# A change to a kernel

A Trainium2 kernel in Tile. Each change is traced through the code before it is run; then its result is given, and at the end why.

## The inputs

From the reference program:

~~~python
D_MODEL = 1024
BATCH = 1
SEQ = 1024
DEPTH = 1
CHUNK = 64
N_META = 16
EPS = 1e-6
POOL_GROUPS = 4
POOL_WINDOWS = (2, 4, 8, 16)
POOL_WIDTH = D_MODEL // 4
POOL_GDIM = POOL_WIDTH // POOL_GROUPS
CONV_WIDTH = D_MODEL // 4
CONV_KSIZE = 31
FOX_HEADS = 8
FOX_HEAD_DIM = 64
FOX_WIDTH = FOX_HEADS * FOX_HEAD_DIM
Q_BLOCK = 128
N_BRANCH = 3
IN_SPLITS = (POOL_WIDTH, CONV_WIDTH, CONV_WIDTH, FOX_WIDTH, FOX_WIDTH, FOX_WIDTH, FOX_HEADS, N_BRANCH * D_MODEL)
N_IN = sum(IN_SPLITS)
N_GROUPS = 4
EXPERTS_PER_GROUP = 4
N_EXPERTS = N_GROUPS * EXPERTS_PER_GROUP
TOP_K = 2
EXPERT_HIDDEN = D_MODEL // 4
MAX_STREAM_OFFSET = 4096
D_RNN = D_MODEL
LRU_BLOCK_W = 256
LRU_BLOCKS = D_RNN // LRU_BLOCK_W
CONV_W = 4
LRU_C = 8.0
MLA_HEADS = 16
V_HEAD = D_MODEL // MLA_HEADS
QK_NOPE = 64
QK_ROPE = 32
QK_HEAD = QK_NOPE + QK_ROPE
Q_LORA = 768
KV_LORA = 256
ROPE_THETA = 10000.0
N_BRANCH_2 = 2
IN_SPLITS_2 = (D_RNN, D_RNN, Q_LORA, KV_LORA, QK_ROPE, N_BRANCH_2 * D_MODEL)
def setup_inputs(seed=0):
    out = dict(first_inputs(seed))
    for name, value in second_inputs(seed + 1).items():
        if name != "x":
            out[name + "_2"] = value
    return out
def setup_inputs(seed=0):
    import zlib
    import numpy as np
    out = dict(_drawn_inputs(seed))
    spreads = {}
    factors = {'router_g_b': 3.791,
     'router_e_b': 6.258,
     'lru_ba_2': 54.642,
     'lru_bx_2': 33.655,
     'q_a_g_2': 4.033,
     'kv_a_g_2': 3.708,
     'q_norm_g_2': 4.871,
     'k_norm_g_2': 4.809,
     'router_group_b_2': 17.303,
     'router_expert_b_2': 13.926}
    for name, (base, spread) in spreads.items():
        noise = np.random.default_rng([zlib.crc32(name.encode()), seed]).standard_normal(out[name].shape)
        drawn = base * np.exp(spread * noise) if base else spread * noise
        out[name] = __import__('jax').numpy.asarray(drawn.astype(out[name].dtype))
    for name, factor in factors.items():
        out[name] = (out[name] * factor).astype(out[name].dtype)
    return out
~~~

## The kernel

This version passes the check below. Parts that the changes do not touch are left out, as marked.

~~~python
from contextlib import ExitStack
import numpy as np
import concourse.bass as bass
import concourse.tile as tile
from concourse import mybir
from concourse._compat import with_exitstack
F32 = mybir.dt.float32
F32R = mybir.dt.float32r
BF = mybir.dt.bfloat16
I32 = mybir.dt.int32
AF = mybir.ActivationFunctionType
OP = mybir.AluOpType
AX = mybir.AxisListType
PSUM = bass.MemoryType.PSUM
DRAM = bass.MemoryType.DRAM
T = 1024
D = 1024
NM = 16
NT = 8
# ... lines 20 to 25 stand in the diff
        nc = self.nc = tc.nc
        self.te, self.ve, self.ac, self.gp, self.sy = nc.tensor, nc.vector, nc.scalar, nc.gpsimd, nc.sync
        ent = ctx.enter_context
        self.cst = ent(tc.tile_pool(name="cst", bufs=1))
        self.slab = ent(tc.tile_pool(name="slab", bufs=1))
        self.psp = ent(tc.tile_pool(name="psp", bufs=8, space=PSUM))
        self.dr = ent(tc.tile_pool(name="dr", bufs=1, space=DRAM))
        ent(tc.manual_schedule())
        self.wq, self.wi, self.wdma, self.wspl = [], 0, 0, 0
        self.wstage, self.wready = {}, {}
        self.LD, self.LS = 3, 1
        self.nsm = 0
# ... lines 38 to 44 stand in the diff
        self.nsm += 1
        return self.cst.tile(shape, dt, name=name or f"c{self.nsm}")
    def s(self, n, dt=F32, tag="sm", bufs=12):
        return self.slab.tile([128, n], dt, name=f"{tag}{n}", tag=f"{tag}{n}", bufs=bufs)
    def d(self, shape, dt, name):
        return self.dr.tile(shape, dt, name=name)
# ... lines 51 to 53 left out
    def w_add(self, loads, n, eng=None, split=True):
        self.wq.append((loads, n, eng, split))
    def w_emit(self, i):
        loads, n, eng, split = self.wq[i]
        st = self.t()
        for dst, src in loads:
# ... lines 60 to 65 left out
        loads, n, eng, split = self.wq[i]
# ... lines 67 to 81 left out
    def w(self):
        self.w_ahead()
        r = self.wready.pop(self.wi)
        self.wi += 1
        return r
# ... lines 87 to 89 left out
    def mm(self, out, lhsT, rhs, start, stop):
        self.te.matmul(out, lhsT, rhs, start=start, stop=stop)
    def consts(self):
        ve, gp, A = self.ve, self.gp, self.A
        jp = self.h(I32)
        gp.iota(jp[:, :128], pattern=[[1, 128]], base=0, channel_multiplier=-1)
        self.idn = self.c([128, 128])
# ... lines 97 to 103 left out
        self.mT1 = self.c([128, 256], BF)
        ve.memset(self.mT1[:, :128], NEG)
        ve.tensor_scalar(self.mT1[:, 128:], jp[:, :128], 0.0, NEG, op0=OP.is_lt, op1=OP.mult)
        self.mQ1 = self.c([128, 128], BF)
        ve.tensor_scalar(self.mQ1, jp[:, :128], 0.0, NEG, op0=OP.is_gt, op1=OP.mult)
        self.mT2 = self.c([128, 256], BF)
# ... lines 110 to 112 left out
        self.mQ2 = self.c([128, 128], BF)
# ... lines 114 to 116 left out
        gp.iota(self.io, pattern=[[1, 128]], base=0, channel_multiplier=0, allow_small_or_imprecise_dtypes=True)
        self.pcol = self.c([128, 1])
        gp.iota(self.pcol, pattern=[[1, 1]], base=0, channel_multiplier=1, allow_small_or_imprecise_dtypes=True)
        self.tid = self.c([128, 16])
        gp.iota(self.tid, pattern=[[1, 8], [0, 2]], base=0, channel_multiplier=0,
                allow_small_or_imprecise_dtypes=True)
        self.one16 = self.c([128, 16, 2])
        ve.memset(self.one16, 0.0)
        self.zero16 = self.c([128, 16, 2])
# ... lines 126 to 128 left out
        for half in range(2):
# ... lines 130 to 137 left out
        self.ones1 = self.c([128, 2])
# ... lines 139 to 143 left out
    def bcast(self, ap, n, tl=None):
        r = self.c([128, n]) if tl is None else tl
        self.gp.dma_start(r[:, :n], bass.AP(tensor=ap.tensor, offset=ap.offset, ap=[[0, 128], [1, n]]))
        return r
    def rstd(self, ss, n, width, rows=128):
        ve = self.ve
# ... lines 150 to 163 left out
    def to_T(self, xs, half, g, uh, ul):
        for k in range(8):
            ps = self.p()
            for i in range(4):
                self.te.transpose(ps[:, i * 128:(i + 1) * 128], xs[i][:, k * 128:(k + 1) * 128], self.idn)
            sl = slice(half * 512, half * 512 + 512)
# ... lines 170 to 176 stand in the diff
        for k in range(nk):
            ks = slice(k * 128, k * 128 + 128)
            for w, us in ((wh, ((uh, 0), (ul, 1))), (wl, ((uh, 0),))):
                for u, j in us:
                    f = k == 0 and w is wh and j == 0
                    e = k == nk - 1 and w is wl
                    self.mm(pa, w[:, ks], u[k][:, 0:512], f, e)
# ... lines 184 to 196 stand in the diff
                ch.append((b1, min(b2, end), b1))
            if end > b2:
                ch.append((b2, end, end - 256))
            for j, (c0, c1, s0) in enumerate(ch):
                n = max(c1 - s0, 256)
                ps = self.p()
                last = j == len(ch) - 1
                self.mm(ps[:, :n], qA[:KM, i * 128:(i + 1) * 128], kA[:KM, s0:s0 + n], True, not last)
# ... lines 205 to 244 stand in the diff
                    c -= 128
                s = self.p()
                ksl = slice(kc, kc + rows)
                qsl = slice(q0 + c, q0 + 512)
                self.mm(s[:rows, c:], kA[:KF, ksl], qA[:KF, qsl], True, False)
                self.mm(s[:rows, c:], kA[:K0, ksl], qB[:K0, qsl], False, False)
                self.mm(s[:rows, c:], kB[:K0, ksl], qA[:K0, qsl], False, not diag)
                if diag:
                    w = 128 + ext
                    self.mm(s[:, c:c + w], self.idb, H["mT"][:, 128 - ext:256], False, True)
                pf, ph, pl = self.h(), self.h(F32R), self.h(F32R)
# ... lines 256 to 277 stand in the diff
            sl = slice(half * 512, half * 512 + 512)
            self.ve.tensor_mul(out[:, sl], y[:, sl], ps)
    def plan_one(self):
# ... lines 281 to 292 stand in the diff
            colt(c0)
        wc = A["w_out_c"][0].rearrange("(k p) c -> p k c", p=128)
        wa = A["w_out_a"][0].rearrange("(k p) c -> p k c", p=128)
        wb = A["w_out_b"][0].rearrange("(k p) c -> p k c", p=128)
        for m in range(8):
            ms = slice(m * 128, m * 128 + 128)
            colt(2312 + 2048 + 128 * m)
            self.w_add([(lambda t: t[:, 0:512].rearrange("p (k c) -> p k c", k=4), wc[:, :, ms])], 512)
        for m in range(8):
            ms = slice(m * 128, m * 128 + 128)
# ... lines 303 to 308 left out
    def u_one(self):
        A = self.A
        self.uh = [self.t(F32R) for _ in range(8)]
        self.ul = [self.t(F32R) for _ in range(8)]
        x = A["x"][0]
        g = self.col(A["norm1_g"][0], 8)
        for half in range(2):
# ... lines 316 to 333 left out
        ps = self.p()
        for k in range(8):
            self.te.transpose(ps[:, k * NM:(k + 1) * NM], mt[:NM, k * 128:(k + 1) * 128], self.idn[:NM, :NM])
        f = self.h()
        self.ve.tensor_tensor(f[:, :128].rearrange("p (k t) -> p k t", k=8),
                              ps[:, :128].rearrange("p (k t) -> p k t", k=8),
# ... lines 340 to 384 stand in the diff
        fb = self.h()
        w, u, l, z, lf = (fb[:, i * n:(i + 1) * n] for i in range(5))
        ve.tensor_scalar(w, x, -1.0, None, op0=OP.mult)
        ve.tensor_tensor(w, w, x, op=OP.min)
        ac.activation(w, w, AF.Exp)
        self.log1p(w, u, l, z)
        ve.tensor_scalar(z, x, 0.0, None, op0=OP.min)
        ve.tensor_sub(lf, z, l)
        fr = self.t()
        lfv = lf.rearrange("p (b h) -> p b h", b=9)
        for b in range(9):
            rows = NM if b == 0 else 128
# ... lines 397 to 409 left out
    def log1p(self, w, u, l, z):
        ve = self.ve
        ve.tensor_scalar(u, w, 1.0, None, op0=OP.add)
        self.ac.activation(l, u, AF.Ln)
        ve.tensor_scalar(u, u, -1.0, None, op0=OP.add)
        ve.tensor_scalar(z, u, 0.0, None, op0=OP.is_equal)
        ve.tensor_add(u, u, z)
        ve.reciprocal(u, u)
        ve.tensor_mul(l, l, u)
# ... lines 419 to 455 stand in the diff
        self.ve.memset(z, 0.0)
        for E, S in self.ES:
            ys = self.ys[E] = self.d([(E + 15) * 128, D], F32, f"ys{E}")
            for b in range(E + S, E + 15):
# ... lines 460 to 491 stand in the diff
        for c in range(2):
# ... lines 493 to 514 left out
        for half in range(2):
# ... lines 516 to 546 left out
        A, ac, ve = self.A, self.ac, self.ve
        pb = self.col(A["pool_b"][0].rearrange("g c -> (g c)"), 2)
        psc = self.col(A["pool_scale"][0], 2)
        self.ya = []
# ... lines 551 to 586 left out
        ac, ve = self.ac, self.ve
        ych = []
        for pr in range(4):
# ... lines 590 to 609 left out
        self.ms = self.d([8, 128, T], F32, "ms1")
# ... lines 611 to 625 left out
        self.ya = self.yb = None
    def ytile(self, W, o, ys, nk):
        wh, wl = W
        pa, pb = self.p(), self.p()
# ... lines 630 to 645 left out
    def mix_out(self, mg, resid, g_ffn, wr_g, wr_e, br_g, br_e, E, tag):
        ac, ve, te = self.ac, self.ve, self.te
        W = [self.w() for _ in range(8)]
# ... lines 649 to 672 left out
        pend = None
        for i in range(8):
# ... lines 675 to 699 left out
            pend = (i, v)
# ... lines 701 to 703 left out
    def route(self, L, E, S, tag):
        ac, ve, te = self.ac, self.ve, self.te
        EG = E // 4
# ... lines 707 to 715 stand in the diff
                return t.rearrange("p (a b c) -> p a b c", b=shape[2], c=shape[3])
            return t
# ... lines 718 to 741 left out
        ve.tensor_tensor(dg, gl, bc(gm, 4), op=OP.subtract)
# ... lines 743 to 753 left out
        ve.scalar_tensor_tensor(es2, oh1, NEG, es, op0=OP.mult, op1=OP.add)
# ... lines 755 to 762 left out
        ve.tensor_scalar(r, d, 1.0, None, op0=OP.add)
# ... lines 764 to 774 left out
        ve.tensor_tensor(Ab, Ak[0], Ak[1], op=OP.add)
# ... lines 776 to 790 left out
        ve.tensor_tensor_scan(oe, n, nov, 0.0, op0=OP.mult, op1=OP.add)
        ve.tensor_sub(ob, oe, nov)
        rk, ov, ex = (mk([128, 16]) for _ in range(3))
# ... lines 794 to 801 left out
        q, rr, bk, t1 = (mk([128, 16]) for _ in range(4))
# ... lines 803 to 808 left out
        ve.tensor_scalar(bk, q, 1.0, None, op0=OP.is_ge)
        ve.tensor_mul(t1, t1, bk)
        ve.tensor_add(bk, ex, t1)
        sl = mk([128, 16])
        ve.scalar_tensor_tensor(sl, bk, 128.0, rr, op0=OP.mult, op1=OP.add)
        slot = sm.tile([128, 16], I32, name="slot", tag="slot", bufs=1)
        ve.tensor_copy(slot, sl)
        ps = self.p()
# ... lines 817 to 836 left out
        ve.tensor_reduce(ei, cmp, axis=AX.X, op=OP.add)
        ve.tensor_scalar(ei, ei, float(E - 1), None, op0=OP.min)
        wf = sm.tile([128, MS, 6], F32, name="wf", tag="wf", bufs=1)
        for kk in range(4):
# ... lines 841 to 844 left out
        ve.tensor_scalar(p4, self.pcol, 4.0, None, op0=OP.mult)
# ... lines 846 to 851 left out
        return dict(cw=cw, slot=slot, idx=idx, wi=wi, E=E, S=S, nr=nr)
# ... lines 853 to 855 left out
        g1 = w1.rearrange("e (p kk k) h -> (e p kk) (k h)", kk=4, k=2)
# ... lines 857 to 877 left out
        ac, ve, te, gp = self.ac, self.ve, self.te, self.gp
        NB = r["E"] + r["S"]
        ys = self.ys[r["E"]]
        X, Hn, HT = {}, {}, {}
# ... lines 882 to 958 left out
        ac, ve, te, gp = self.ac, self.ve, self.te, self.gp
        E, S = r["E"], r["S"]
        g1 = w1.rearrange("e (p kk k) h -> (e p kk) (k h)", kk=4, k=2)
# ... lines 962 to 1016 left out
        gp, ve = self.gp, self.ve
# ... lines 1018 to 1027 left out
    def plan_two(self):
        A = self.A
        wk = A["w_in_2"][0].rearrange("(k p) c -> p k c", p=128)
# ... lines 1031 to 1058 left out
        A, ve = self.A, self.ve
        fg = self.t()
# ... lines 1061 to 1063 left out
        self.uh = [self.t(F32R) for _ in range(8)]
        self.ul = [self.t(F32R) for _ in range(8)]
        for half in range(2):
# ... lines 1067 to 1083 left out
    def lru(self):
        A, ac, ve = self.A, self.ac, self.ve
# ... lines 1086 to 1091 left out
        ve.tensor_tensor(w, w, lam, op=OP.min)
# ... lines 1093 to 1098 left out
        self.yas = self.d([8, 128, T], F32, "yas")
        self.g1s = self.d([8, 128, T], F32, "g1s")
        for hb in range(4):
# ... lines 1102 to 1163 left out
            for j in range(2):
                c = 2 * hb + j
                pa, pb, _ = self.projT(self.w(), self.uh, self.ul)
                g = self.t()
                ac.activation(g[:, 0:512], pa, AF.Sigmoid)
                ac.activation(g[:, 512:1024], pb, AF.Sigmoid)
                self.gp.dma_start(self.g1s[c], g[:, :T])
    def latents(self):
        A, ac, ve = self.A, self.ac, self.ve
        gq = self.col(A["q_a_g_2"][0], 6)
# ... lines 1174 to 1179 stand in the diff
                pa, pb, _ = self.projT(self.w(), self.uh, self.ul)
                hi, lo = self.t(F32R), self.t(F32R)
                if acc is None:
                    acc = self.t()
                for ps, half in ((pa, 0), (pb, 1)):
                    sl = slice(half * 512, half * 512 + 512)
# ... lines 1186 to 1189 left out
                    else:
                        sq = self.h()
                        ac.activation(sq, ps, AF.Square)
                        ve.tensor_add(acc[:, sl], acc[:, sl], sq)
                lst.append((hi, lo))
            ps = self.p()
            for i in range(8):
                self.te.matmul(ps[:, 2 * i:2 * i + 2], acc[:, i * 128:(i + 1) * 128], self.ones1,
# ... lines 1198 to 1210 stand in the diff
                for j, u in ((0, self.uh), (1, self.ul)):
                    self.te.matmul(ps[:, i * 32:(i + 1) * 32], u[k].bitcast(F32)[:, cs],
# ... lines 1213 to 1223 stand in the diff
        ab = self.t()
        an = iter([ab[:, i * 128:(i + 1) * 128] for i in range(8)])
        ang = next(an)
        a3 = lambda t: t.rearrange("p (t i) -> p t i", i=16)
        ve.tensor_tensor(a3(ang), pos[:, :, None].to_broadcast([128, 8, 16]),
                         fr[:, None, :].to_broadcast([128, 8, 16]), op=OP.mult)
        tp = 2 * np.pi
        c1 = 6.28125
# ... lines 1232 to 1234 left out
        for shift in (0.25, 0.0):
# ... lines 1236 to 1245 left out
            ve.tensor_scalar(r, r, 3.1415925, -3.1415925, op0=OP.min, op1=OP.max)
            o = next(an)
# ... lines 1248 to 1266 stand in the diff
        gkc = self.c([128, 1])
        ve.memset(self.qcol, sc)
        self.gp.dma_start(gkc[:64], A["q_norm_g_2"].rearrange("o p -> p o")[0:64])
        ve.tensor_scalar(self.qcol[:64], gkc[:64], sc, None, op0=OP.mult)
# ... lines 1271 to 1273 left out
    def rope(self, x1, x2, tb, o1, o2, a, n):
        ve = self.ve
        tb_ = self.h()
        v = []
        for j in range(4):
            t = tb_[:, j * a * n:(j + 1) * a * n]
            v.append(t.rearrange("p (a n) -> p a n", a=a) if len(x1.shape) == 3 else
                     t.rearrange("p (a h n) -> p a h n", a=x1.shape[1], h=x1.shape[2]))
        for j, x in enumerate((x1, x2, x1, x2)):
# ... lines 1283 to 1301 stand in the diff
                pq, pk = self.p(), self.p()
                for kk in range(6):
                    wh, wl = WQ[kk // 2]
                    o = (kk % 2) * 384
                    uh, ul = self.qc[kk]
# ... lines 1307 to 1312 stand in the diff
                    for u, w in ((uh, wh), (uh, wl), (ul, wh)):
                        self.mm(pk, u[:, cs], w[:, kk * 512:kk * 512 + 512],
                                kk == 0 and u is uh and w is wh, kk == 1 and u is ul)
                rq, rv = self.rq[:, i:i + 1], self.rkv[:, i:i + 1]
                pkv = pk.rearrange("p (h c) -> p h c", h=4)
                ac.activation(qv[:, ii].rearrange("p h c -> p (h c)"), pq[:, :384], AF.Copy, scale=rq)
                ac.activation(kv[:, ii, :, 0:64], pkv[:, :, 0:64], AF.Copy, scale=rv)
                o = (i % 4) * 264
                vhv = vh[i // 4][:, o:o + 264].rearrange("p (h c) -> p h c", h=4)
                vlv = vl[i // 4][:, o:o + 264].rearrange("p (h c) -> p h c", h=4)
# ... lines 1323 to 1330 stand in the diff
            ac.activation(s2.rearrange("p (i h c) -> p i h c", i=2, h=4), kv[:, :, :, 0:64], AF.Square)
            ve.tensor_reduce(sv[:, 1], s2.rearrange("p (i h c) -> p i h c", i=2, h=4), axis=AX.X, op=OP.add)
            ve.tensor_tensor(sv[:, 1], sv[:, 1],
                             self.kss[:, 2 * ip:2 * ip + 2, None].to_broadcast([128, 2, 4]), op=OP.add)
# ... lines 1335 to 1339 left out
            ve.tensor_tensor(kv[:, :, :, 64:96],
                             self.kr[:, 2 * ip:2 * ip + 2, None, :].to_broadcast([128, 2, 4, 32]),
                             rv4[:, 1, :, :, None].to_broadcast([128, 2, 4, 32]), op=OP.mult)
            tb = [t[:, 2 * ip:2 * ip + 2, None, :].to_broadcast([128, 2, 4, 16]) for t in self.rt]
# ... lines 1344 to 1412 stand in the diff
        b1, b2 = {}, {}
        self.ES = ((16, S1), (32, S2))
        self.plan_one()
        self.plan_moe(A["exp_w1"][0], A["exp_w3"][0], A["exp_w2"][0], 16, S1, b1)
        self.plan_two()
        self.plan_moe(A["w_gate_2"][0], A["w_up_2"][0], A["w_down_2"][0], 32, S2, b2)
# ... lines 1419 to 1425 stand in the diff
        self.conv_one()
        self.pool_one()
        self.merge_one()
        self.uh = self.ul = None
# ... lines 1430 to 1480 left out
~~~

## The check

Each version is built for the chip and then run in the instruction-level simulator with its race detector on. The run must end, and the outputs must be finite and agree with the reference within bounds. A version can fail by a data race, a semaphore race, a deadlock, NaN or inf, wrong values, a read of memory that it has not written, or a refusal by the build. The simulator fills memory that was never written with NaN and refuses most reads of bytes that still belong to an earlier tile. Tile gives a tile its slot at its first write; tiles of one tag take their slots in the order in which the code first writes them, while other ready work may be reordered; a deadlock over slots is found when the kernel is built. The race detector takes semaphore waits and drains, with what follows from them, as order. Queue order serves between TensorE's matmuls and transposes, except in the row-tile case below; on another engine it does not order a compute instruction's write after an earlier compute instruction's read, whatever the distance. It also counts as data races, when nothing orders them, two engines on one PSUM bank and 32-partition quadrant, reads included; two matmuls from different row tiles of one tiling mode into one bank and quadrant; and two Pool instructions in which different Q7 cores both read or both write the same 16 partitions, the cores being counted from each operand's start partition. A wait on an engine's compute instruction covers its earlier compute instructions. Most reads of SBUF or PSUM bytes last written under another tensor's name are refused, padding included.

## Change 1, to the kernel above

~~~diff
--- before.py
+++ after.py
@@ -20,6 +20,25 @@
 SLOT = 1056
 NEG = -1.0e30
 EPS = 1e-6
+class Side:
+    def __init__(self, ratio):
+        self.q, self.done, self.unit, self.credit, self.ratio = [], set(), -1, 0.0, ratio
+    def add(self, tag, gen, after=-1):
+        self.q.append((tag, gen, after))
+    def step(self):
+        tag, gen, _ = self.q[0]
+        try:
+            self.credit -= next(gen)
+        except StopIteration:
+            self.q.pop(0)
+            self.done.add(tag)
+    def pull(self, cost):
+        self.credit = min(self.credit + cost * self.ratio, 3000.0)
+        while self.credit > 0 and self.q and self.q[0][2] <= self.unit:
+            self.step()
+    def ensure(self, tag):
+        while tag not in self.done:
+            self.step()
 class Kern:
     def __init__(self, ctx, tc, A, out, dbg=None):
         self.ctx, self.tc, self.A, self.out, self.dbg_out = ctx, tc, A, out, dbg or {}
@@ -38,7 +57,7 @@
     def t(self, dt=F32):
         return self.slab.tile([128, SLOT], dt, name="s4", tag="s4", bufs=39)
     def h(self, dt=F32):
-        return self.slab.tile([128, 512], dt, name="s2", tag="s2", bufs=9)
+        return self.slab.tile([128, 512], dt, name="s2", tag="s2", bufs=12)
     def p(self):
         return self.psp.tile([128, 512], F32, name="ps", tag="ps", bufs=8)
     def c(self, shape, dt=F32, name=None):
@@ -170,7 +189,7 @@
             self.ac.activation(uh[k][:, sl], ps, AF.Copy, scale=g[:, k:k + 1])
             self.ve.scalar_tensor_tensor(ul[k][:, sl], ps, g[:, k:k + 1], uh[k][:, sl],
                                          op0=OP.mult, op1=OP.subtract)
-    def projT(self, W, uh, ul, um=None, nk=8):
+    def projT_g(self, W, uh, ul, um=None, nk=8):
         wh, wl = W
         pa, pb = self.p(), self.p()
         pm = self.p() if um else None
@@ -184,13 +203,22 @@
                     self.mm(pb, w[:, ks], u[k][:, 512:1024], f, e)
                     if um:
                         self.mm(pm[:, :NM], w[:, ks], um[j][:, k * NM:(k + 1) * NM], f, e)
+            yield 1300
         return pa, pb, pm
-    def attn_max(self, H):
+    def projT(self, *a, **k):
+        g = self.projT_g(*a, **k)
+        while True:
+            try:
+                next(g)
+            except StopIteration as e:
+                return e.value
+    def attn_max(self, H, half):
         qA, kA, KM, off = H["qA"], H["kA"], H["KM"], H["off"]
-        mx = self.slab.tile([128, 8, 3], F32, name="mx", tag="mx", bufs=2)
+        mx = self.slab.tile([128, 4, 3], F32, name="mx", tag="mx", bufs=3)
         b1, b2 = off + 384, off + 896
-        self.ve.memset(mx, NEG)
-        for i in range(8):
+        self.gp.memset(mx, NEG)
+        for ii in range(4):
+            i = 4 * half + ii
             end = off + 128 * (i + 1)
             ch = [(0, min(b1, end), 0)]
             if end > b1:
@@ -205,40 +233,51 @@
                 if last:
                     o = end - 128 - s0
                     self.mm(ps[:, o:o + 128], self.idb, H["mQ"], False, True)
-                self.ve.tensor_reduce(mx[:, i, j:j + 1], ps[:, c0 - s0:c1 - s0], axis=AX.X, op=OP.max)
-            yield
-        m = self.s(8, tag="mm", bufs=2)
+                self.ve.tensor_reduce(mx[:, ii, j:j + 1], ps[:, c0 - s0:c1 - s0], axis=AX.X, op=OP.max)
+                yield n / 2.4
+        m = self.s(4, tag="mm", bufs=3)
         self.ve.tensor_reduce(m, mx, axis=AX.X, op=OP.max)
+        yield 0
         ps = self.p()
-        self.te.transpose(ps[:8, :128], m, self.idn)
-        m8 = self.slab.tile([8, 128], F32R, name="m8", tag="m8", bufs=2)
-        self.ac.activation(m8, ps[:8, :128], AF.Copy, scale=-1.0)
+        self.te.transpose(ps[:4, :128], m, self.idn)
+        m8 = self.slab.tile([4, 128], F32R, name="m8", tag="m8", bufs=3)
+        self.ac.activation(m8, ps[:4, :128], AF.Copy, scale=-1.0)
         r = H["KF"] - 1
-        self.gp.dma_start(qA[r:r + 1, 0:T].rearrange("o (b q) -> o b q", b=8), m8)
-        yield
-    def attn_main(self, H, side):
-        qA, qB, kA, kB, K0, KF, off = (H[x] for x in ("qA", "qB", "kA", "kB", "K0", "KF", "off"))
-        for half in range(2):
+        self.gp.dma_start(qA[r:r + 1, half * 512:half * 512 + 512].rearrange("o (b q) -> o b q", b=4), m8)
+        yield 130
+    def attn_stream(self, units, side, lag=2):
+        pend, later = [], []
+        def pv(it):
+            H, U, half, j, rows, c, ph, pl, first, last = it
+            if first:
+                U["pv"] = self.p()
+            o = U["pv"]
+            vh, vl = H["v"](j)
+            self.mm(o[:66, c:], vh[:rows], ph[:rows, c:512], first, False)
+            self.mm(o[:66, c:], vh[:rows], pl[:rows, c:512], False, False)
+            if first:
+                U["keep"] = (vl, ph)
+            else:
+                self.mm(o[:66, c:], vl[:rows], ph[:rows, c:512], False, False)
+            if last:
+                vl, ph = U.pop("keep")
+                self.mm(o[:66, :], vl, ph, False, True)
+                f = H["done"](half, U.pop("pv"))
+                if f:
+                    later.append([4, f])
+        for u, (tag, geth, half) in enumerate(units):
+            side.unit = u
+            side.ensure(tag)
+            H = geth()
+            qA, qB, kA, kB, K0, KF, off = (H[x] for x in ("qA", "qB", "kA", "kB", "K0", "KF", "off"))
             q0 = 512 * half
             blocks = [(j, off + 128 * j, 128) for j in range(4 * half + 4)]
             if off:
                 blocks.insert(1, (-1, 0, NM))
-            pv = self.p()
-            pend = []
-            def pvs(item, last):
-                j, rows, c, ph, pl = item
-                vh, vl = H["v"](j)
-                first = j == 0
-                self.mm(pv[:66, c:], vh[:rows], ph[:rows, c:512], first, False)
-                self.mm(pv[:66, c:], vh[:rows], pl[:rows, c:512], False, False)
-                if not first:
-                    self.mm(pv[:66, c:], vl[:rows], ph[:rows, c:512], False, False)
-                else:
-                    H["keep"] = (vl, ph)
-            for j, kc, rows in blocks:
-                qs = max(q0, 128 * j)
+            U = {}
+            for n, (j, kc, rows) in enumerate(blocks):
                 diag = j >= 4 * half
-                c = qs - q0
+                c = max(q0, 128 * j) - q0
                 ext = 0
                 if 512 - c < 256:
                     ext = 128
@@ -256,22 +295,23 @@
                 self.ac.activation(pf[:rows, c:], s[:rows, c:], AF.Exp)
                 self.ac.activation(ph[:rows, c:], pf[:rows, c:], AF.Copy)
                 self.ve.tensor_sub(pl[:rows, c:], pf[:rows, c:], ph[:rows, c:])
-                pend.append((j, rows, c, ph, pl))
-                next(side, None)
-                if len(pend) > 1:
-                    pvs(pend.pop(0), False)
-            while pend:
-                pvs(pend.pop(0), False)
-            vl, ph = H["keep"]
-            self.mm(pv[:66, :], vl, ph, False, True)
-            H["done"](half, pv)
+                pend.append((H, U, half, j, rows, c, ph, pl, n == 0, n == len(blocks) - 1))
+                side.pull((512 - c) * 6 / 2.4)
+                while len(pend) > lag:
+                    pv(pend.pop(0))
+                for x in later:
+                    x[0] -= 1
+                while later and later[0][0] <= 0:
+                    later.pop(0)[1]()
+        while pend:
+            pv(pend.pop(0))
+        for x in later:
+            x[1]()
     def attn_evac(self, y, hh, half, pv, rl):
         self.ac.activation(y[hh * 64:hh * 64 + 64, half * 512:half * 512 + 512], pv[:64, :], AF.Copy)
         r = 32 * (2 * hh + half)
-        self.ve.tensor_copy(rl[r:r + 1, :], pv[64:65, :])
-    def attn_norm(self, y, rl, out):
-        rr = self.h()
-        self.ve.reciprocal(rr, rl)
+        self.ac.activation(rl[r:r + 1, :], pv[64:65, :], AF.Copy)
+    def attn_norm(self, y, rr, out):
         for half in range(2):
             ps = self.p()
             self.te.matmul(ps, self.sel[half], rr, start=True, stop=True)
@@ -281,12 +321,21 @@
         A = self.A
         w_in = A["w_in"][0]
         wk = w_in.rearrange("(k p) c -> p k c", p=128)
-        for j in range(4):
-            self.w_add([(lambda t: t[:, :1040].rearrange("p (k c) -> p k c", k=2),
-                         wk[:, 2 * j:2 * j + 2, 1792:2312])], 1040)
+        def vpiece(grp):
+            n, c0 = (264, 1792) if grp == 0 else (256, 2048)
+            for j in range(2):
+                loads = [(lambda t, n=n: t[:, :4 * n].rearrange("p (k c) -> p k c", k=4)[:, :, n - 256:n],
+                          wk[:, 4 * j:4 * j + 4, c0:c0 + 256])]
+                if grp == 0:
+                    loads.append((lambda t, n=n: t[:, :4 * n].rearrange("p (k c) -> p k c", k=4)[:, :, 0:8],
+                                  wk[:, 4 * j:4 * j + 4, 2304:2312]))
+                self.w_add(loads, 4 * n)
+        vpiece(0)
         def colt(c0):
             self.w_add([(lambda t: t[:, :1024].rearrange("p (k c) -> p k c", k=8), wk[:, :, c0:c0 + 128])], 1024)
         for pr in range(4):
+            if pr == 2:
+                vpiece(1)
             colt(1280 + 128 * pr)
             colt(768 + 128 * pr)
         for c0 in (256, 512, 384, 640, 0, 128):
@@ -340,45 +389,45 @@
                               g[:, :, None].to_broadcast([128, 8, NM]), op=OP.mult)
         self.um = [self.c([128, 128], F32R), self.c([128, 128], F32R)]
         self.split(f[:, :128], self.um[0], self.um[1])
-    def v_one(self):
+    def v_one(self, grp):
         A, ve, ac = self.A, self.ve, self.ac
-        W = [self.w() for _ in range(4)]
-        self.vh = [self.t(F32R) for _ in range(5)]
-        self.vl = [self.t(F32R) for _ in range(5)]
-        bf = self.bcast(A["b_forget"][0], 8)
-        fg = self.c([128, 9, 8], name="fg")
-        ve.memset(fg, 0.0)
+        W = [self.w() for _ in range(2)]
+        nc_ = 264 if grp == 0 else 256
+        vh = [self.t(F32R) for _ in range(3)]
+        vl = [self.t(F32R) for _ in range(3)]
+        if grp == 0:
+            self.V = {}
+            bf = self.bcast(A["b_forget"][0], 8)
+            fg = self.c([128, 9, 8], name="fg")
+            ve.memset(fg, 0.0)
+        self.V[grp] = (vh, vl)
         for b in range(9):
             rows = NM if b == 0 else 128
-            p0, p1 = self.p(), self.p()
+            p0 = self.p()
             for k in range(8):
                 if b == 0:
                     uh, ul = self.um[0][:, k * NM:(k + 1) * NM], self.um[1][:, k * NM:(k + 1) * NM]
                 else:
                     cs = slice((b - 1) * 128, b * 128)
                     uh, ul = self.uh[k][:, cs], self.ul[k][:, cs]
-                wh, wl = W[k // 2]
-                o = (k % 2) * 520
+                wh, wl = W[k // 4]
+                o = (k % 4) * nc_
                 for u, w in ((uh, wh), (uh, wl), (ul, wh)):
                     f, e = k == 0 and u is uh and w is wh, k == 7 and u is ul
-                    self.mm(p0[:rows, :260], u, w[:, o:o + 260], f, e)
-                    self.mm(p1[:rows, :260], u, w[:, o + 260:o + 520], f, e)
-            vt, vv = self.vh[b // 2], self.vl[b // 2]
-            o = (b % 2) * 528
-            hv = vt[:rows, o:o + 528].rearrange("p (h c) -> p h c", h=8)
-            lv = vv[:rows, o:o + 528].rearrange("p (h c) -> p h c", h=8)
-            p0v = p0[:rows, :256].rearrange("p (h c) -> p h c", h=4)
-            ac.activation(hv[:, 0:4, 0:64], p0v, AF.Copy)
-            ve.tensor_sub(lv[:, 0:4, 0:64], p0v, hv[:, 0:4, 0:64])
-            f = self.h()
-            ac.activation(f[:rows, 0:4], p0[:rows, 256:260], AF.Copy)
-            ac.activation(f[:rows, 4:264], p1[:rows, :260], AF.Copy)
-            fv = f[:rows, :256].rearrange("p (h c) -> p h c", h=4)
-            ac.activation(hv[:, 4:8, 0:64], fv, AF.Copy)
-            ve.tensor_sub(lv[:, 4:8, 0:64], fv, hv[:, 4:8, 0:64])
-            ve.tensor_copy(hv[:, :, 64:66], self.one16[:rows, 0:8, :])
-            ve.tensor_copy(lv[:, :, 64:66], self.zero16[:rows, 0:8, :])
-            ve.tensor_add(fg[:rows, b, :], f[:rows, 256:264], bf[:rows, :])
+                    self.mm(p0[:rows, :nc_], u, w[:, o:o + nc_], f, e)
+            o = (b % 4) * 264
+            hv = vh[b // 4][:rows, o:o + 264].rearrange("p (h c) -> p h c", h=4)
+            lv = vl[b // 4][:rows, o:o + 264].rearrange("p (h c) -> p h c", h=4)
+            a = 8 if grp == 0 else 0
+            pv = p0[:rows, a:a + 256].rearrange("p (h c) -> p h c", h=4)
+            ac.activation(hv[:, :, 0:64], pv, AF.Copy)
+            ve.tensor_sub(lv[:, :, 0:64], pv, hv[:, :, 0:64])
+            self.gp.tensor_copy(hv[:, :, 64:66], self.one16[:rows, 0:4, :])
+            self.gp.tensor_copy(lv[:, :, 64:66], self.zero16[:rows, 0:4, :])
+            if grp == 0:
+                ve.tensor_add(fg[:rows, b, :], p0[:rows, 0:8], bf[:rows, :])
+        if grp:
+            return
         self.fg = fg
         n = 72
         x = fg.rearrange("p b h -> p (b h)")
@@ -419,37 +468,38 @@
         ve.tensor_mul(l, l, w)
         ve.tensor_mul(z, z, w)
         ve.tensor_add(l, l, z)
-    def qk_one(self, pr):
+    def qk_one(self, pr, Hs):
         ac, ve = self.ac, self.ve
-        Hs = []
+        pa, pb, pm = yield from self.projT_g(self.w(), self.uh, self.ul, self.um)
         for hh in range(2):
-            H = dict(qA=self.t(F32R), qB=self.t(F32R), kA=self.t(F32R), kB=self.t(F32R), K0=64, KM=66, KF=67,
-                     off=NM, mQ=self.mQ1, mT=self.mT1, h=2 * pr + hh)
-            ve.tensor_copy(H["qA"][64:67, :T], self.ones1[64:67, 0:1].to_broadcast([3, T]))
+            h = 2 * pr + hh
+            H = Hs[h] = dict(kA=self.t(F32R), kB=self.t(F32R), K0=64, KM=66, KF=67, off=NM, mQ=self.mQ1, mT=self.mT1)
             ve.tensor_copy(H["kA"][64:67, :1040], self.ones1[64:67, 0:1].to_broadcast([3, 1040]))
-            h = H["h"]
             self.gp.dma_start(H["kA"][64:66, :1040], self.Fd[h])
             def v(j, h=h):
                 b = j + 1
-                o = (b % 2) * 528 + h * 66
-                return self.vh[b // 2][:, o:o + 66], self.vl[b // 2][:, o:o + 66]
+                o = (b % 4) * 264 + (h % 4) * 66
+                vh, vl = self.V[h // 4]
+                return vh[b // 4][:, o:o + 66], vl[b // 4][:, o:o + 66]
             H["v"] = v
-            Hs.append(H)
-        pa, pb, pm = self.projT(self.w(), self.uh, self.ul, self.um)
-        for hh, H in enumerate(Hs):
             rs = slice(hh * 64, hh * 64 + 64)
             for ps, c0, n in ((pm, 0, NM), (pa, NM, 512), (pb, NM + 512, 512)):
                 ac.activation(H["kA"][0:64, c0:c0 + n], ps[rs, :n], AF.Copy)
                 ve.tensor_sub(H["kB"][0:64, c0:c0 + n], ps[rs, :n], H["kA"][0:64, c0:c0 + n])
-        yield Hs
-        pa, pb, _ = self.projT(self.w(), self.uh, self.ul)
-        for hh, H in enumerate(Hs):
+            yield 0
+    def q_one(self, pr, Hs):
+        ac, ve = self.ac, self.ve
+        pa, pb, _ = yield from self.projT_g(self.w(), self.uh, self.ul)
+        for hh in range(2):
+            H = Hs[2 * pr + hh]
+            H["qA"], H["qB"] = self.t(F32R), self.t(F32R)
+            ve.tensor_copy(H["qA"][64:67, :T], self.ones1[64:67, 0:1].to_broadcast([3, T]))
             rs = slice(hh * 64, hh * 64 + 64)
             for ps, c0 in ((pa, 0), (pb, 512)):
                 ac.activation(H["qA"][0:64, c0:c0 + 512], ps[rs, :], AF.Copy, scale=0.125)
                 ve.scalar_tensor_tensor(H["qB"][0:64, c0:c0 + 512], ps[rs, :], 0.125, H["qA"][0:64, c0:c0 + 512],
                                         op0=OP.mult, op1=OP.subtract)
-        yield
+            yield 0
     def make_ys(self):
         self.ys = {}
         z = self.t()
@@ -460,32 +510,46 @@
                 self.gp.dma_start(ys[b * 128:(b + 1) * 128, :], z[:, :D])
     def attn_one(self):
         self.ycs = self.d([4, 128, T], F32, "ycs")
-        none = iter(())
-        Hs = None
-        nxt = None
-        for pr in range(4):
-            if nxt is None:
-                g = self.qk_one(pr)
-                Hs = next(g)
-                for _ in g:
-                    pass
-                for _ in self.attn_max(Hs[0]):
-                    pass
-            y = self.t()
-            rl = self.h()
-            self.ve.memset(rl, 1.0)
-            for hh in range(2):
-                H = Hs[hh]
-                H["done"] = lambda half, pv, hh=hh: self.attn_evac(y, hh, half, pv, rl)
-                if hh == 0:
-                    side = self.attn_max(Hs[1])
-                else:
-                    side = none
-                self.attn_main(H, side)
-                for _ in side:
-                    pass
-            self.attn_norm(y, rl, y)
-            self.gp.dma_start(self.ycs[pr], y[:, :T])
+        Hs, Y = {}, {}
+        def done(half, pv, h):
+            pr, hh = divmod(h, 2)
+            if hh == 0 and half == 0:
+                y, rl = self.t(), self.h()
+                self.gp.memset(rl, 1.0)
+                Y[pr] = (y, rl)
+            y, rl = Y[pr]
+            self.attn_evac(y, hh, half, pv, rl)
+            if hh and half:
+                rr = self.h()
+                self.ve.reciprocal(rr, rl)
+                def fin():
+                    self.attn_norm(y, rr, y)
+                    self.gp.dma_start(self.ycs[pr], y[:, :T])
+                return fin
+        def lazy(f, *a):
+            yield from f(*a)
+        def mx(h, half):
+            yield from self.attn_max(Hs[h], half)
+        for grp in range(2):
+            side = Side(1.0)
+            if grp:
+                self.v_one(1)
+            for pr in (2 * grp, 2 * grp + 1):
+                a = 0 if pr % 2 == 0 else 1
+                side.add(("K", pr), lazy(self.qk_one, pr, Hs), a and 1)
+                side.add(("Q", pr), lazy(self.q_one, pr, Hs), a and 2)
+                for h in (2 * pr, 2 * pr + 1):
+                    for half in range(2):
+                        side.add((h, half), mx(h, half))
+            units = []
+            for h in range(4 * grp, 4 * grp + 4):
+                def geth(h=h):
+                    H = Hs[h]
+                    H["done"] = lambda half, pv: done(half, pv, h)
+                    return H
+                for half in range(2):
+                    units.append(((h, half), geth, half))
+            self.attn_stream(units, side)
     def conv_one(self):
         A, ac, ve = self.A, self.ac, self.ve
         cw = self.c([128, 2, 31])
@@ -707,9 +771,13 @@
         MS = 15
         NB = E + MS
         sm = self.slab
-        def mk(shape, dt=F32, name="rt"):
+        ar = []
+        def mk(shape):
             n = int(np.prod(shape[1:]))
-            t = sm.tile([128, n], dt, name=f"rt{n}", tag=f"rt{n}", bufs=16 if n <= 16 else 8)
+            if not ar or ar[-1][1] + n > SLOT:
+                ar.append([self.t(), 0])
+            t = ar[-1][0][:, ar[-1][1]:ar[-1][1] + n]
+            ar[-1][1] += n
             if len(shape) == 3:
                 return t.rearrange("p (a b) -> p a b", b=shape[2])
             if len(shape) == 4:
@@ -1174,6 +1242,7 @@
         gv = self.col(A["kv_a_g_2"][0], 2)
         self.qc, self.kvc = [], []
         stat = []
+        lt = self.lt = self.t()
         for lst, g, n in ((self.qc, gq, 6), (self.kvc, gv, 2)):
             acc = None
             for c in range(n):
@@ -1198,13 +1267,14 @@
                                start=True, stop=True)
             ss = self.s(8, tag="lt", bufs=2)
             ve.tensor_copy(ss, ps[:, :16].rearrange("p (t o) -> p t o", o=2)[:, :, 0])
-            r = self.c([128, 8])
+            r = lt[:, 1024 + 8 * len(stat):1032 + 8 * len(stat)]
             ve.tensor_copy(r, self.rstd(ss, n * 128, 8))
             stat.append(r)
         self.rq, self.rkv = stat
         wkp = self.w()
         ps = self.p()
-        kp = self.c([128, 8, 32], name="kp")
+        lt = self.lt
+        kp = lt[:, 768:1024].rearrange("p (t c) -> p t c", t=8)
         for i in range(8):
             cs = slice(i * 128, i * 128 + 128)
             for k in range(8):
@@ -1213,11 +1283,12 @@
                                    wkp[:, k * 32:(k + 1) * 32], start=k == 0 and j == 0, stop=k == 7 and j == 1)
         ve.tensor_copy(kp, ps[:, :256].rearrange("p (t c) -> p t c", t=8))
         self.uh = self.ul = None
+        rkt = self.t()
         pos_i = self.s(8, I32, tag="pi", bufs=1)
         self.gp.dma_start(pos_i, A["positions_2"].rearrange("o (t p) -> p (o t)", p=128))
         pos = self.s(8, tag="pf", bufs=1)
         ve.tensor_copy(pos, pos_i)
-        fr = self.c([128, 16])
+        fr = rkt[:, 704:720]
         f = np.float32(10000.0) ** (-np.arange(16, dtype=np.float32) / np.float32(16))
         for i in range(16):
             ve.memset(fr[:, i:i + 1], float(f[i]))
@@ -1248,19 +1319,20 @@
             ac.activation(o, r, AF.Sin)
             tabs.append(o)
         cos, sin = tabs
-        gqn = self.bcast(A["q_norm_g_2"][0], 96)
-        gkn = self.bcast(A["k_norm_g_2"][0], 96)
-        def tab(base, g, o):
-            t = self.c([128, 128])
+        gqn, gkn = rkt[:, 512:608], rkt[:, 608:704]
+        self.bcast(A["q_norm_g_2"][0], 96, gqn)
+        self.bcast(A["k_norm_g_2"][0], 96, gkn)
+        def tab(base, g, o, t):
             ve.tensor_tensor(a3(t), a3(base), g[:, None, o:o + 16].to_broadcast([128, 8, 16]), op=OP.mult)
             return a3(t)
-        self.rt = [tab(cos, gqn, 64), tab(sin, gqn, 80), tab(sin, gqn, 64), tab(cos, gqn, 80)]
-        rk = [tab(cos, gkn, 64), tab(sin, gkn, 80), tab(sin, gkn, 64), tab(cos, gkn, 80)]
-        self.kr = self.c([128, 8, 32], name="kr")
+        tabs4 = ((cos, 64), (sin, 80), (sin, 64), (cos, 80))
+        self.rt = [tab(b, gqn, o, lt[:, j * 128:(j + 1) * 128]) for j, (b, o) in enumerate(tabs4)]
+        rk = [tab(b, gkn, o, rkt[:, j * 128:(j + 1) * 128]) for j, (b, o) in enumerate(tabs4)]
+        self.kr = lt[:, 512:768].rearrange("p (t c) -> p t c", t=8)
         self.rope(kp[:, :, 0:16], kp[:, :, 16:32], rk, self.kr[:, :, 0:16], self.kr[:, :, 16:32], 8, 16)
         q = self.h()
-        ve.tensor_mul(q[:, :256], kp.rearrange("p t c -> p (t c)"), kp.rearrange("p t c -> p (t c)"))
-        self.kss = self.c([128, 8])
+        ve.tensor_mul(q[:, :256], lt[:, 768:1024], lt[:, 768:1024])
+        self.kss = lt[:, 1040:1048]
         ve.tensor_reduce(self.kss, q[:, :256].rearrange("p (t c) -> p t c", t=8), axis=AX.X, op=OP.add)
         self.qcol = self.c([128, 1])
         sc = 96.0 ** -0.5
@@ -1283,19 +1355,19 @@
             ve.tensor_tensor(v[j], x, tb[j], op=OP.mult)
         ve.tensor_tensor(o1, v[0], v[1], op=OP.subtract)
         ve.tensor_tensor(o2, v[2], v[3], op=OP.add)
-    def heads_two(self, g):
+    def heads_two(self, g, G):
         ac, ve = self.ac, self.ve
         WQ = [self.w() for _ in range(3)]
         WV = self.w()
         qt, kt = [], []
         vh, vl = [self.t(F32R) for _ in range(2)], [self.t(F32R) for _ in range(2)]
+        G[g] = (qt, kt, vh, vl)
         for ip in range(4):
             q, k = self.t(), self.t()
             qv = q[:, :768].rearrange("p (i h c) -> p i h c", i=2, h=4)
             kv = k[:, :768].rearrange("p (i h c) -> p i h c", i=2, h=4)
             st = self.s(16, tag="st", bufs=3)
             sv = st.rearrange("p (a i h) -> p a i h", a=2, i=2)
-            sq = self.t()
             for ii in range(2):
                 i = 2 * ip + ii
                 cs = slice(i * 128, i * 128 + 128)
@@ -1307,6 +1379,8 @@
                     for u, w in ((uh, wh), (uh, wl), (ul, wh)):
                         self.mm(pq[:, :384], u[:, cs], w[:, o:o + 384],
                                 kk == 0 and u is uh and w is wh, kk == 5 and u is ul)
+                    if kk % 2:
+                        yield 970
                 for kk in range(2):
                     wh, wl = WV
                     uh, ul = self.kvc[kk]
@@ -1323,8 +1397,10 @@
                 ac.activation(vhv[:, :, 0:64], pkv[:, :, 64:128], AF.Copy, scale=rv)
                 ve.scalar_tensor_tensor(vlv[:, :, 0:64], pkv[:, :, 64:128], rv, vhv[:, :, 0:64],
                                         op0=OP.mult, op1=OP.subtract)
-                ve.tensor_copy(vhv[:, :, 64:66], self.one16[:, 0:4, :])
-                ve.tensor_copy(vlv[:, :, 64:66], self.zero16[:, 0:4, :])
+                self.gp.tensor_copy(vhv[:, :, 64:66], self.one16[:, 0:4, :])
+                self.gp.tensor_copy(vlv[:, :, 64:66], self.zero16[:, 0:4, :])
+                yield 1300
+            sq = self.t()
             ac.activation(sq[:, :768], q[:, :768], AF.Square)
             ve.tensor_reduce(sv[:, 0], sq[:, :768].rearrange("p (i h c) -> p i h c", i=2, h=4), axis=AX.X, op=OP.add)
             s2 = self.h()
@@ -1344,69 +1420,84 @@
             self.rope(qv[:, :, :, 64:80], qv[:, :, :, 80:96], tb, qv[:, :, :, 64:80], qv[:, :, :, 80:96], 8, 16)
             qt.append(qv)
             kt.append(kv)
-        return qt, kt, vh, vl
-    def headT(self, G, hh):
-        qt, kt, vh, vl = G
+            yield 0
+    def headT(self, G, h, half, Hs):
+        qt, kt, vh, vl = G[h // 4]
+        hh = h % 4
         ac, ve = self.ac, self.ve
-        H = dict(qA=self.t(F32R), qB=self.t(F32R), kA=self.t(F32R), kB=self.t(F32R), K0=96, KM=96, KF=97, off=0,
-                 mQ=self.mQ2, mT=self.mT2)
-        ve.tensor_copy(H["kA"][96:97, :T], self.ones1[96:97, 0:1].to_broadcast([1, T]))
-        for half in range(2):
-            sl = slice(half * 512, half * 512 + 512)
-            for src, a, b in ((kt, "kA", "kB"), (qt, "qA", "qB")):
-                ps = self.p()
-                for i in range(4):
-                    j = 4 * half + i
-                    self.te.transpose(ps[:96, i * 128:(i + 1) * 128], src[j // 2][:, j % 2, hh, :], self.idn)
-                if a == "kA":
-                    ac.activation(H[a][:96, sl], ps[:96], AF.Copy)
-                    ve.tensor_sub(H[b][:96, sl], ps[:96], H[a][:96, sl])
-                else:
-                    ac.activation(H[a][:96, sl], ps[:96], AF.Copy, scale=self.qcol[:96])
-                    ve.scalar_tensor_tensor(H[b][:96, sl], ps[:96], self.qcol[:96], H[a][:96, sl],
-                                            op0=OP.mult, op1=OP.subtract)
-                yield H
-        def v(j):
-            o = (j % 4) * 264 + hh * 66
-            return vh[j // 4][:, o:o + 66], vl[j // 4][:, o:o + 66]
-        H["v"] = v
+        if half == 0:
+            H = Hs[h] = dict(qA=self.t(F32R), qB=self.t(F32R), kA=self.t(F32R), kB=self.t(F32R), K0=96, KM=96,
+                             KF=97, off=0, mQ=self.mQ2, mT=self.mT2)
+            ac.activation(H["kA"][96:97, :T], self.ones1[96:97, 0:1].to_broadcast([1, T]), AF.Copy)
+            def v(j):
+                o = (j % 4) * 264 + hh * 66
+                return vh[j // 4][:, o:o + 66], vl[j // 4][:, o:o + 66]
+            H["v"] = v
+        H = Hs[h]
+        sl = slice(half * 512, half * 512 + 512)
+        for src, a, b in ((kt, "kA", "kB"), (qt, "qA", "qB")):
+            ps = self.p()
+            for i in range(4):
+                j = 4 * half + i
+                self.te.transpose(ps[:96, i * 128:(i + 1) * 128], src[j // 2][:, j % 2, hh, :], self.idn)
+            if a == "kA":
+                ac.activation(H[a][:96, sl], ps[:96], AF.Copy)
+                ve.tensor_sub(H[b][:96, sl], ps[:96], H[a][:96, sl])
+            else:
+                ac.activation(H[a][:96, sl], ps[:96], AF.Copy, scale=self.qcol[:96])
+                ve.scalar_tensor_tensor(H[b][:96, sl], ps[:96], self.qcol[:96], H[a][:96, sl],
+                                        op0=OP.mult, op1=OP.subtract)
+            yield 550
     def attn_two(self):
-        ve = self.ve
+        ve, gp = self.ve, self.gp
         self.ms = self.d([8, 128, T], F32, "ms")
-        def ready(G, hh, box):
-            for H in self.headT(G, hh):
-                box["H"] = H
-                yield
-            yield from self.attn_max(box["H"])
-        for g in range(4):
-            G = self.heads_two(g)
-            box = {}
-            for _ in ready(G, 0, box):
-                pass
-            for hh in range(4):
-                H = box["H"]
-                if hh % 2 == 0:
-                    y = self.t()
-                    rl = self.h()
-                    ve.memset(rl, 1.0)
-                H["done"] = lambda half, pv, hh=hh, y=y, rl=rl: self.attn_evac(y, hh % 2, half, pv, rl)
-                nb = {}
-                side = ready(G, hh + 1, nb) if hh < 3 else iter(())
-                self.attn_main(H, side)
-                for _ in side:
-                    pass
-                box = nb
-                if hh % 2:
-                    c = 2 * g + hh // 2
-                    self.attn_norm(y, rl, y)
+        Hs, Y, G = {}, {}, {}
+        def done(half, pv, h):
+            c, hh = divmod(h, 2)
+            if hh == 0 and half == 0:
+                y, rl = self.t(), self.h()
+                gp.memset(rl, 1.0)
+                Y[c] = (y, rl)
+            y, rl = Y[c]
+            self.attn_evac(y, hh, half, pv, rl)
+            if hh and half:
+                rr = self.h()
+                ve.reciprocal(rr, rl)
+                ya, g1 = self.t(), self.t()
+                self.sy.dma_start(ya[:, :T], self.yas[c])
+                self.sy.dma_start(g1[:, :T], self.g1s[c])
+                def fin():
+                    self.attn_norm(y, rr, y)
                     if c == 0:
                         self.dbg("yb2", y[:, :T])
-                    ya, g1 = self.t(), self.t()
-                    self.sy.dma_start(ya[:, :T], self.yas[c])
-                    self.sy.dma_start(g1[:, :T], self.g1s[c])
-                    ve.tensor_mul(y[:, :T], y[:, :T], g1[:, :T])
-                    ve.tensor_add(y[:, :T], y[:, :T], ya[:, :T])
-                    self.gp.dma_start(self.ms[c], y[:, :T])
+                    gp.tensor_tensor(y[:, :T], y[:, :T], g1[:, :T], op=OP.mult)
+                    gp.tensor_tensor(y[:, :T], y[:, :T], ya[:, :T], op=OP.add)
+                    gp.dma_start(self.ms[c], y[:, :T])
+                return fin
+        def unit(h, half):
+            yield from self.headT(G, h, half, Hs)
+            yield from self.attn_max(Hs[h], half)
+        def group(g):
+            for n, x in enumerate(self.heads_two(g, G)):
+                yield x
+            yield from unit(4 * g, 0)
+        side = Side(0.5)
+        units = []
+        for h in range(16):
+            g, hh = divmod(h, 4)
+            if hh == 0:
+                side.add((h, 0), group(g), 8 * g - 2)
+                side.add((h, 1), unit(h, 1), 8 * g - 1)
+            else:
+                for half in range(2):
+                    side.add((h, half), unit(h, half), 2 * (h - 1) + half)
+            def geth(h=h):
+                H = Hs[h]
+                H["done"] = lambda half, pv: done(half, pv, h)
+                return H
+            for half in range(2):
+                units.append(((h, half), geth, half))
+        self.attn_stream(units, side)
     def run(self):
         A = self.A
         S1, S2 = 8, 3
@@ -1419,7 +1510,7 @@
         self.consts()
         self.u_one()
         self.dbg("uT0", self.uh[0].bitcast(F32)[:, :T])
-        self.v_one()
+        self.v_one(0)
         self.attn_one()
         self.make_ys()
         self.dbg("yc0", self.ycs[0])
~~~

### Trace

**Step 1. Inventory by hunk.**
- `Side`: a Python queue of generators with `after` gates. No memory.
- `h`: tag `s2` goes from 9 to 12 slots. `t` (tag `s4`) stays at `bufs=39`.
- `projT_g`, `projT`: generator form of the projection, three `ps` tiles held across yields.
- `attn_max`: per half; `mx`, `mm`, `m8` shrink and get 3 slots; the memset moves to Pool.
- `attn_stream`: one stream over (head, half) units, PV lag 2, `later` callbacks.
- `attn_evac`, `attn_norm`: row copy moves to ScalarE; the reciprocal moves to the caller.
- `plan_one`, `v_one(grp)`: V in two groups of 4 heads, 3+3 `s4` tiles.
- `qk_one`, `q_one`, `attn_one`: K and Q made ahead inside the stream.
- `mk`: routing temporaries carved from `s4`.
- `latents` and tables: constants move into `lt` and `rkt` (`s4`).
- `heads_two`, `headT`, `attn_two`: generators, so group g+1 is built inside group g's stream.

**Step 2. Space.** `s2` grows by 3 × 2048 = 6144 bytes and `m8` by 512. Against that, eight 512-byte tables, `kp` and `kr` (1024 each), two 384-byte rows and every `rt{n}` tag leave. The total cannot be formed, but the net change is downward.

**Step 3. V layout in `v_one`.** Nine blocks at `b // 4` need tiles 0, 1, 2, which are allocated. `o` is at most 3·264 = 792, and 792 + 264 = 1056 = `SLOT`. For group 0, n = 264: forget columns land at 0:8 and V at 8:264, and the reads `p0[:rows, 0:8]` and `a = 8` match. For group 1, `n - 256` = 0 and `a = 0`. The queue order (V0, K0, Q0, K1, Q1, V1, K2, ...) equals the `w()` order. The indices agree.

**Step 4. New Pool operands.** `self.gp.tensor_copy(hv[:, :, 64:66], ...)`, `gp.memset(rl, 1.0)` and `gp.tensor_tensor(y...)` are all SBUF and start at partition 0, so core k meets the same 16 partitions every time. The Trainium skill's PSUM page bars Pool from PSUM; no operand here is PSUM. ScalarE's row copy `pv[64:65]` to `rl[r:r+1]` is a PSUM read into SBUF at r = 0, 32, 64 or 96, which is allowed.

**Step 5. Are `lt` and `rkt` written before they are read?** `rt` is 0:512, `kr` 512:768, `kp` 768:1024, `rq` 1024:1032, `rkv` 1032:1040, `kss` 1040:1048: disjoint, each filled in `latents` before `heads_two` reads it. `rkt` holds `rk` at 0:512, `gqn` 512:608, `gkn` 608:704, `fr` 704:720. No unwritten read.

**Step 6. PSUM and `s2` slots in the stream.** A suspended `projT_g` holds 3 banks, `pv` 1, and a score tile or side tile 1 or 2 more: within 8. For `s2`, three pending items hold 6, the kept `ph` 1, `rl` and `rr` 2, and side work 1 or 2: within 12.

**Step 7. `s4` in `attn_one`: do 39 slots hold?** K1 may begin at unit 1. Live then: `uh`/`ul` 16, V 6, heads 0 and 1 at 4 each, `y` 1 = 31. During the projection the weight pair makes 33 plus staged look-ahead; afterwards `kA`/`kB` of heads 2 and 3 make 35 plus look-ahead. Q1 is gated to unit 2, when head 0's four tiles are finished: 16 + 6 + 4 + 4 + 1 = 31, then 35 with the new Q tiles. The lines of `w_ahead` are left out; with up to four look-ahead tiles this still fits. The gates serve their purpose here.

**Step 8. `s4` in `attn_two`, first group.** `ensure((0, 0))` runs `heads_two(0, G)` with no stream tiles live. Long-lived: `qc` 6 pairs and `kvc` 2 pairs = 16, and `lt` 1. `WQ` and `WV` hold 4 pairs = 8 until the last matmul of ip = 3. At ip = 3, ii = 0, when `ac.activation(qv...)` and `ac.activation(kv...)` first write the fourth `q` and `k`: `vh`/`vl` 4, `q`/`k` 8. Sum 16 + 1 + 8 + 4 + 8 = 37, plus look-ahead stages. That leaves two slots. `sq` is first written after both `ii` trips, so at ip = 3 the weights are finished by then.

**Step 9. `s4` in `attn_two`, group 1.** `side.add((h, 0), group(g), 8 * g - 2)` opens group 1 at unit 6 (head 3, half 0). Its ip = 3 has the same 37 tiles, since `qc`, `kvc`, `lt` and four weight pairs are needed by ii = 1 still to come, and the new group's tiles by it or by `headT` and the PV calls after it. What of the running stream is live besides?
- The generator may run inside `pull` at units 6 and 7, or finish in `ensure((4, 0))` at unit 8. Unit 8 is the latest, and the lightest.
- There, `pend` still holds two items of unit 7, because `while len(pend) > lag` with lag 2 leaves j = 6 and j = 7. They read old `vh[1]` and `vl[1]`, and `U["keep"]` holds old `vl[0]` for the closing matmul: 3 tiles.
- `y` of heads 2 and 3 was first written when unit 4's last PV item was popped, and its last half arrives only with that pending PV: 1 tile.

The need is 37 + 3 + 1 = 41 in 39 slots, with no look-ahead counted. If the generator gets that far in units 6 or 7, head 3's `qA, qB, kA, kB` add four more.

**Step 10. Can something free a slot?** The holders are released by instructions written after the blocked write: the pending `pv(it)` calls follow `side.ensure(tag)`, and the weight pairs need ii = 1 of the same trip. `ent(tc.manual_schedule())` leaves little reason to expect the pending PV to move ahead. Suppose it did: the three V tiles go, but `y` stays, because its finish runs through `ya, g1 = self.t(), self.t()`, which are later first writes of the same tag. That gives 38, and if two staged weights (`st = self.t()` in `w_emit`) are live as well, two more make 40. Still above 39, though the exact look-ahead lies in left-out lines.

**Step 11. How did the earlier text fit?** `heads_two` ran to its end between streams: 16 + 8 + 4 + 8 = 36 plus look-ahead, with every head, `y` and old V finished earlier in the code. The overlap is what adds the excess; `bufs=39` did not move.

**Step 12. Remaining places.** In `mk`, one to several `s4` tiles replace the `rt` tags; most of its callers are left out. `fin` reads `rr` and `y` while both are alive. Nothing there fails earlier.

**Step 13. Weighing.** The shortage in step 9 holds at every placement of the generator in written order: the fourth `q` or `k` of group 1 waits on a slot whose release waits on later instructions. The build's slot check should meet this cycle before any simulation. The doubt left is the unseen look-ahead and how far the builder reorders. The forecast is a deadlock over `s4` slots in `attn_two`.

Verdict before the run: it deadlocks (chance of passing: 12 in 100).

### Result

The version read memory that it had not written, or went out of bounds.

~~~text
RuntimeError: Attempt to read data for sbuf tensor s4_14800 (id: 2016) accessed memory that's potentially conflicting with
  - s4_14198 (line 58, id: 1955)
~~~

## Trying a fix

The message says that a read of `s4_14800` touches bytes still belonging to `s4_14198`; it names no instruction. The printed read that must fail this way is in `attn_max`, and `s4_14800` is likely head 0's `kA` in `attn_two`. `headT` now fills rows 0:96 of `kA` only in columns 0:512 before `attn_max(Hs[h], 0)` runs. At i = 3 with `off` = 0, `end` is 512 and `b1` is 384. The chunk (384, 512, 384) is widened by `n = max(c1 - s0, 256)` to columns 384:640, so 512:640 are unwritten. The change's split into halves exposed the padding; formerly both halves came first. In `attn_one`, `kA` is complete. The repair must pad leftwards, as the `b2` chunk already does. Filling `kA` earlier would undo the split.

~~~diff
--- before.py
+++ after.py
@@ -223,5 +223,5 @@
             ch = [(0, min(b1, end), 0)]
             if end > b1:
-                ch.append((b1, min(b2, end), b1))
+                ch.append((b1, min(b2, end), min(b1, end - 256)))
             if end > b2:
                 ch.append((b2, end, end - 256))
~~~

At i = 3 the start becomes 256 for `off` = 0 and 272 for `off` = 16, so the read ends at `end`. The reduced columns become 128:256 and the mask offset `o` becomes 128, both following from `s0`. From i = 4 on, `s0` stays `b1`. The smallest chunks read 0:256, already written. No tile or bank is added. The remaining risk is a different fault later in the stream, hidden by this stop, or one in left-out lines. Chance of passing: 82 in 100.

The patched version passed the check.

The run confirms that the build and the whole check pass with the left-padded chunk; it does not single out which tile was `s4_14800`, and the patched version was not run on a chip. The patch cures the fault by removing the read of unfinished columns. It adds no order and gives up no part of the change. "The repair must pad leftwards" and "Filling `kA` earlier would undo the split" are too strong: writing zeros to columns 512:640 before the read would also give it written bytes, and would keep the split.

## Why change 1 failed

The rule comes from the check: most reads of bytes that still belong to an earlier tile are refused, even where no later instruction uses what the read yields. The old `ready` protected these lines: it ran `headT` through both halves before `attn_max`.

A chip would not be harmed by this read: the stray columns land in `ps[:, 128:256]`, while the reduce takes 0:128, and the Trainium skill's TensorE page has each streamed column of `rhs` yield its own output column. Not run.

The trace in hindsight. No step ran the `attn_max` loop. Step 1 noted smaller buffers and step 6 only counted slots, so `n = max(c1 - s0, 256)` was never evaluated for `off` = 0. Setting `sl = slice(half * 512, half * 512 + 512)` beside `kA[:KM, s0:s0 + n]` at `ii` = 3 would have shown it.

Steps 9 and 10 were false as a proof. The first run reached a memory read, so the build found no slot cycle, and the patched version passes with the same 39 slots and the same generators. Steps 9 and 10 took the weight pairs as held behind the blocked write, though `manual_schedule` fixes the order only within each engine: the blocked write is ScalarE's, and the ii = 1 matmuls that release the weight pairs are TensorE's and need not wait behind it. Step 10 tried moving the pending PV ahead, got 38, which fits 39, and passed the limit only by adding two look-ahead tiles that no printed line establishes. Step 13 then said that the shortage "holds at every placement of the generator in written order", and forecast a deadlock from it.

To carry over. When a producer that filled a whole tile is split into halves, evaluate each consumer's widest slice, including padding such as `max(..., 256)`, at the last block of the first half, and compare it with the columns written by then.
